# A change to a kernel

A Trainium2 kernel in Tile. Each change is traced through the code before it is run; then its result is given, and at the end why.

## The inputs

From the reference program:

~~~python
D_MODEL = 1024
BATCH = 1
SEQ = 1024
DEPTH = 1
GRID_W = 64
CTX_LEN = 256
D_HY = D_MODEL // 4
D_HG = D_MODEL // 2
D_FN = D_MODEL // 4
D_MIX = D_HY + D_HG + D_FN
HY_ORDER = 2
HY_SHORT_CONV = 3
HY_BANDS = 16
HY_EMB_DIM = 1 + 2 * HY_BANDS
HY_FILTER_HIDDEN = 64
HY_DECAY_TARGET = 1e-2
HY_FAST_DECAY_PCT = 0.3
HY_SLOW_DECAY_PCT = 1.5
D_HY_PROJ = (HY_ORDER + 1) * D_HY
HG_HEAD_DIM = 128
HG_HEADS = D_HG // HG_HEAD_DIM
HG_CHUNK = 64
HG_PROJ = 5 * D_HG
FN_GROUPS = 4
FN_GROUP_DIM = D_FN // FN_GROUPS
D_PROJ = D_HY_PROJ + HG_PROJ + D_FN
N_EXPERTS = 16
N_GROUPS = 4
EXPERTS_PER_GROUP = N_EXPERTS // N_GROUPS
TOP_K = 2
D_EXPERT = 512
N_MOD = 6
RMS_EPS = 1e-6
POS_BASE = 10000.0
kernel_name = "hybrid_hyena_hgrn2_fnet_moe_dit"
~~~

The reference program's inputs, by name, type and shape:

~~~text
x: float32 [1, 1024, 1024]
c: float32 [1, 1024]
ctx: float32 [1, 256, 1024]
c_ctx: float32 [1024]
ada_w: float32 [1, 1024, 6144]
ada_b: float32 [1, 6144]
norm1_g: float32 [1, 1024]
norm2_g: float32 [1, 1024]
w_in: float32 [1, 1024, 3584]
w_out: float32 [1, 1024, 1024]
hy_conv_w: float32 [1, 3, 768]
hy_conv_b: float32 [1, 768]
hy_filt_w1: float32 [1, 33, 64]
hy_filt_b1: float32 [1, 64]
hy_filt_w2: float32 [1, 64, 64]
hy_filt_b2: float32 [1, 64]
hy_filt_w3: float32 [1, 64, 1024]
hy_filt_freq: float32 [1, 64]
hy_bias: float32 [1, 2, 256]
hy_norm_g: float32 [1, 256]
hg_lower_bounds: float32 [1, 2, 512]
hg_norm_g: float32 [1, 512]
fn_w: float32 [1, 4, 64, 64]
fn_b: float32 [1, 256]
fn_norm_g: float32 [1, 256]
router_w: float32 [1024, 16]
router_b: float32 [16]
moe_w_gate: float32 [1, 16, 1024, 512]
moe_w_up: float32 [1, 16, 1024, 512]
moe_w_down: float32 [1, 16, 512, 1024]
final_norm_g: float32 [1024]
~~~

## The kernel

This version passes the check below. Parts that the changes do not touch are left out, as marked.

~~~python
import math
from contextlib import ExitStack
import numpy as np
import concourse.bass as bass
import concourse.tile as tile
from concourse import mybir
F32 = mybir.dt.float32
F32R = mybir.dt.float32r
I32 = mybir.dt.int32
U32 = mybir.dt.uint32
BF = mybir.dt.bfloat16
U8 = mybir.dt.uint8
AF = mybir.ActivationFunctionType
OP = mybir.AluOpType
PS = bass.MemoryType.PSUM
DR = bass.MemoryType.DRAM
P = 128
D = 1024
KD = D // P
H = P // 2
L = 1024
NT = L // P
# ... lines 23 to 37 left out
def hilo(a):
    a = np.asarray(a, np.float64)
    hi = round_hi(a.astype(np.float32))
    lo = round_hi((a - hi.astype(np.float64)).astype(np.float32))
    return hi, lo
def shape_constants():
# ... lines 44 to 61 left out
    t = np.linspace(0, 1, L, dtype=f32)
    w = (f32(2.0 * math.pi) * np.arange(L, dtype=f32) / f32(L)).astype(f32)
# ... lines 64 to 122 left out
LAT = 0.25
# ... lines 124 to 134 left out
class Weave:
    def __init__(self, tc):
        self.tc = tc
        self.clock = dict(pe=0.0, dve=0.0, act=0.0, pool=0.0, dma=0.0)
        self.done = {}
        self.ends = {}
    def load(self, name, us, at=0.0):
        c = self.clock
        c["dma"] = max(c["dma"], at) + us
        self.ends[name] = c["dma"] + 2.0
    def start(self, t):
        kind, *x = t[2]
        if kind == "need":
            return -1.0 if x[0] in self.done else None
        if kind == "pe":
            return max(t[1], self.clock["pe"])
        if kind == "v":
            return max([t[1]] + [self.clock[e] for e, us in x[0].items() if us])
        return t[1] if kind == "bg" else -1.0
    def step(self, t, s, live):
        kind, *x = t[2]
        c = self.clock
        if kind == "pe":
            t[1] = c["pe"] = s + x[0]
        elif kind in ("v", "bg"):
            end = []
            for e, us in x[0].items():
                if us:
                    c[e] = max(c[e], t[1]) + us
                    end.append(c[e])
            end = max(end, default=t[1]) + LAT * len(end)
            if kind == "v":
                t[1] = end
            elif x[1]:
                self.ends[x[1]] = end + x[2]
        elif kind == "load":
            self.load(x[0], x[1], t[1])
        elif kind == "wait":
            t[1] = max(t[1], self.ends[x[0]])
        elif kind == "set":
            self.done[x[0]] = t[1]
        elif kind == "need":
            t[1] = max(t[1], self.done[x[0]])
        elif kind == "call":
            x[0]()
        else:
            assert kind == "spawn"
            self.n += 1
            self.begin(x[0], t[1], live, x[1] if len(x) > 1 else self.n, t[4])
    def more(self, task, lead):
        if not lead:
            return next(task, None)
        with self.tc.high_priority(offset=lead):
            return next(task, None)
    def begin(self, task, at, live, rank, lead):
        r = self.more(task, lead)
        if r is not None:
            live.append([task, at, r, rank, lead])
    def run(self, *tasks, lead=()):
        live = []
        at = max(self.clock[e] for e in ("pe", "dve", "act"))
        for self.n, g in enumerate(tasks):
            self.begin(g, at, live, self.n, lead[self.n] if lead else 0)
        while live:
            s, _, t = min((s, t[3], t) for t in live if (s := self.start(t)) is not None)
            self.step(t, s, live)
            t[2] = self.more(t[0], t[4])
            if t[2] is None:
                live.remove(t)
def V(dve=0.0, act=0.0, pool=0.0):
    return ("v", dict(dve=dve, act=act, pool=pool))
def B(dve=0.0, act=0.0, pool=0.0, name=None, late=0.0):
    return ("bg", dict(dve=dve, act=act, pool=pool), name, late)
def T(us):
    return ("pe", us)
class Kern:
    def __init__(self, tc, io):
        self.tc = tc
        self.nc = tc.nc
        self.io = io
        self.t4 = 2
    def bank(self, p=P, n=512, name="bank"):
        return self.psc.tile([P, 512], F32, tag="bank", name=name)[:p, :n]
    def pbank(self, p=P, n=512, name="pbank"):
        return self.psp.tile([P, 512], F32, tag="bank", name=name)[:p, :n]
    def split(self, hi, lo, src, eng="act", leng="dve"):
        nc = self.nc
        if eng == "act":
            nc.scalar.activation(hi, src, AF.Copy)
# ... lines 224 to 232 stand in the diff
        nc.tensor.matmul(out, lh, rl, start=False, stop=False)
        nc.tensor.matmul(out, ll, rh, start=False, stop=stop)
    def consts(self):
        nc, io, p = self.nc, self.io, self.pp
        self.ident = p.tile([P, P], F32, name="ident")
        nc.sync.dma_start(self.ident, io["ident"])
        self.prm = p.tile([P, NPRM], F32, name="prm")
        nc.sync.dma_start(self.prm, io["prm"])
        self.onesr = p.tile([P, P], F32R, name="onesr")
        self.ones = self.onesr.bitcast(F32)
        nc.vector.tensor_scalar(self.onesr, self.ident, 0.0, 1.0, op0=OP.mult, op1=OP.add)
        self.half = p.tile([P, 1], F32, name="half")
        nc.vector.memset(self.half, 0.5)
        self.hgh = p.tile([P, 4], F32, name="hgh")
        nc.vector.tensor_scalar(self.hgh, self.pcol("hgg", 0, 4), 0.5, None, op0=OP.mult)
        self.s0 = p.tile([P, 2, 4, P], F32, name="s0")
        self.y3 = self.s0.rearrange("p d h v -> p (d h v)")
    def pcol(self, name, i, w=1):
        a, b = PC[name]
        assert a + i + w <= b
        return self.prm[:, a + i : a + i + w]
    def filters(self):
        tc = self.tc
        with tc.tile_pool(name="flo", bufs=1, side="right") as p:
            hh = p.tile([P, 512], F32R, name="hh")
            hl = p.tile([P, 512], F32R, name="hl")
            sdh = p.tile([P, 2, 512], F32R, name="sdh")
            sdl = p.tile([P, 2, 512], F32R, name="sdl")
            with tc.tile_pool(name="mlp", bufs=1, side="right") as q:
                yield from self.filter_mlp(q, hh, hl, sdh, sdl)
            with tc.tile_pool(name="flt", bufs=1, side="right") as q:
                for o in range(2):
                    yield from self.filter_spectra(q, o, hh, hl, sdh, sdl)
    def filter_mlp(self, p, hh, hl, sdh, sdl):
        nc, io = self.nc, self.io
        zt = p.tile([33, L], F32, name="zt")
        nc.sync.dma_start(zt, io["zt"])
        w1 = p.tile([33, 64], F32, name="w1")
        nc.sync.dma_start(w1, io["fw1"])
        w2 = p.tile([P, 64], F32, name="w2")
        fp = p.tile([P, 3], F32, name="fp")
        w3 = p.tile([P, 2, 2, 256], F32, name="w3")
        sides = [slice(0, H), slice(H, P)]
        for t, src in ((fp, io["fprm"]), (w2, io["fw2"]), (w3, io["fw3"].rearrange("p (o d c) -> p o d c", o=2, d=2))):
            for r in sides:
                nc.sync.dma_start(t[r], src)
        fb = p.tile([P, 2], F32, name="fb")
        nc.vector.tensor_scalar(fb, fp[:, 1:3], fp[:, 0:1], None, op0=OP.mult)
        h = None
        for i in range(2):
            yield T(1.8)
            ps = self.bank()
            for f, r in enumerate(sides):
                if i:
                    nc.tensor.matmul(ps[r], w2[r], h[r], start=True, stop=True)
                else:
                    nc.tensor.matmul(ps[r], w1, zt[:, f * 512 : f * 512 + 512], start=True, stop=True)
            if i:
                yield B(3.0, 0.6)
                nc.vector.tensor_scalar(w3, w3, 0.5 / 2048, None, op0=OP.mult)
                sd = p.tile([P, 2, 512], F32, name="sd")
                for o in range(2):
                    nc.vector.tensor_add(sd[:, o, :256], w3[:, o, 0], w3[:, o, 1])
                    nc.vector.tensor_sub(sd[:, o, 256:], w3[:, o, 0], w3[:, o, 1])
                self.split(sdh, sdl, sd)
            yield V(2.5, 1.2)
            a = p.tile([P, 512], F32, name="farg", bufs=2)
            nc.scalar.activation(a, ps, AF.Identity, scale=fp[:, 0:1], bias=fb[:, i : i + 1])
            r = p.tile([P, 512], F32, name="frnd", bufs=2)
            nc.vector.tensor_scalar(r, a, 1.0 / (2.0 * math.pi), MAGIC, op0=OP.mult, op1=OP.add)
            nc.vector.tensor_scalar(r, r, -MAGIC, None, op0=OP.add)
            nc.vector.scalar_tensor_tensor(a, r, -TWO_PI_HI, a, op0=OP.mult, op1=OP.add)
            nc.vector.scalar_tensor_tensor(a, r, -TWO_PI_LO, a, op0=OP.mult, op1=OP.add)
            nc.vector.tensor_scalar(a, a, 3.1415925, -3.1415925, op0=OP.min, op1=OP.max)
            h = p.tile([P, 512], F32, name="fh", bufs=2)
            nc.scalar.activation(h, a, AF.Sin)
        yield V(0.6, 0.6)
        self.split(hh, hl, h)
    def filter_spectra(self, p, o, hh, hl, sdh, sdl):
        nc, io = self.nc, self.io
# ... lines 313 to 318 left out
        for c in range(4):
# ... lines 320 to 340 left out
            if c == 0:
# ... lines 342 to 349 left out
                self.split(r5h, r5l, r5)
            s = p.tile([P, 2, 256], F32, name="fsum", bufs=1)
            nc.vector.tensor_add(s, x, y)
            self.split(ah[:, c], al[:, c], s.rearrange("p s c -> p (s c)"), leng="pool")
# ... lines 354 to 356 left out
            self.split(dh[:, c], dl[:, c], d.rearrange("p s c -> p (s c)"), leng="pool")
        yield ("wait", ("fs", 3))
        for b in range(4):
            th, tl = self.conv_table("fw", b, behind=self.aws[1 + b][3][:, 0, :1] if o == 0 and b < 2 else None)
            half = []
            for par in range(2):
                ps = self.bank()
                for j in range(2):
# ... lines 365 to 368 left out
                    last = par == 1 and j == 1
                    self.mm3(ps, th[:, i0], tl[:, i0], ah[:, c], al[:, c], j == 0, False)
                    self.mm3(ps, th[:, i1], tl[:, i1], dh[:, c], dl[:, c], False, last)
# ... lines 372 to 385 left out
    def conv_table(self, kind, b, at=None, behind=None):
        nc, io = self.nc, self.io
# ... lines 388 to 396 left out
    def ada_cond(self):
        nc, io, p = self.nc, self.io, self.pp
# ... lines 399 to 402 left out
        nc.scalar.activation(self.cs[:, :, 0:2], cc, AF.Silu)
# ... lines 404 to 406 left out
        nc, io = self.nc, self.io
        ps = self.bank(name="adaps")
# ... lines 409 to 461 left out
        nc, io = self.nc, self.io
# ... lines 463 to 499 left out
    def norm1_load(self, src, g0, gn, which):
        nc, p = self.nc, self.nrm
        ss = p.tile([P, 4], F32, name="ss", bufs=2)
        xs = []
        for i in range(gn):
            t = g0 + i
            if which == 0:
# ... lines 507 to 510 left out
            else:
                xt = p.tile([P, D], F32, name="xt", bufs=2)
                nc.sync.dma_start(xt, src[t * P : t * P + P])
            if which == 0:
# ... lines 515 to 524 left out
            xs.append(xt)
        yield V(1.0, 0.5)
        r = self.rstd(p, ss[:, :gn], D, "n1")
        return xs, r
    def norm1_out(self, xs, r, g0, gn, hi, lo, which):
        nc, p = self.nc, self.nrm
        yield V(0.65 * gn)
        for i in range(gn):
            nc.vector.tensor_scalar(xs[i], xs[i], r[:, i : i + 1], None, op0=OP.mult)
        w = gn * P
        for k in range(KD):
            yield T(0.08 * gn)
            ps = self.bank(P, w, name="trps")
            for i in range(gn):
                nc.tensor.transpose(ps[:, i * P : i * P + P], xs[i][:, k * P : k * P + P], self.ident)
            yield B(0.85, 0.85)
            v = p.tile([P, w], F32, name="hv", bufs=2)
            nc.scalar.activation(
                v, ps, AF.Identity, scale=self.scale1[:, k, which : which + 1], bias=self.shift[:, k, which : which + 1]
            )
            dst = slice(g0 * P, g0 * P + w)
            self.split(hi[:, k, dst], lo[:, k, dst], v, eng="act" if k % 2 else "dve")
    def hx_tiles(self):
        self.hxh, self.hxl = (self.hx.tile([P, KD, L], F32R, tag=f"hx{i}", name="hx") for i in range(2))
        return self.hxh, self.hxl
    def norm1(self, src, n, tiles, which):
        groups = []
        for g0 in range(0, n // P, 4):
            gn = min(4, n // P - g0)
            xs, r = yield from self.norm1_load(src, g0, gn, which)
            groups.append((xs, r, g0, gn))
        yield ("need", "mod")
        hi, lo = tiles()
        for xs, r, g0, gn in groups:
            yield from self.norm1_out(xs, r, g0, gn, hi, lo, which)
    def load_w(self, ct, leng="dve"):
# ... lines 561 to 565 left out
        self.split(wh, wl, raw, leng=leng)
        return wh, wl
    def w_cost(self, ct, leng="dve"):
        return B(1.2 if leng == "dve" else 0.0, 1.0, 2.3 if leng == "pool" else 0.0, name=("w", ct), late=3.5)
# ... lines 570 to 572 left out
    def proj(self, ct, after=None, leng="dve"):
# ... lines 574 to 591 left out
    def hyena_in(self, ct, after, pool, tag, leng="dve"):
# ... lines 593 to 595 left out
        out = pool.tile([P, L], F32, tag=tag, name="u", bufs=1)
# ... lines 597 to 615 left out
    def conv_fwd(self, o, u, p, gh, gl):
# ... lines 617 to 629 left out
        r5 = p.tile([1, 256], F32, tag="be", name="r5", bufs=2)
        nc.vector.tensor_scalar(r5, pr, math.sqrt(2.0), None, op0=OP.mult)
        self.split(u5h, u5l, r5)
        dh = p.tile([P, 4, 512], F32R, name="dh", bufs=1)
        dl = p.tile([P, 4, 512], F32R, name="dl", bufs=1)
        for c in range(4):
# ... lines 636 to 643 left out
            self.split(dh[:, c], dl[:, c], ps)
        yield ("wait", "cf")
        for b in range(4):
# ... lines 647 to 650 left out
            for par in range(2):
                ps = self.bank(name="fwps")
                for i in range(2):
                    yield T(0.7)
                    cs = slice(i * 256, i * 256 + 256)
                    for j in range(2):
                        c = 2 * par + j
                        ti = (2 * par + i) * 2 + j
                        last = j == 1 and not (par == 0 and i == 0)
                        self.mm3(ps[:, cs], th[:, ti], tl[:, ti], dh[:, c, cs], dl[:, c, cs], j == 0, last)
# ... lines 661 to 680 left out
            e = p.tile([P, L], F32, tag="t4", name="py", bufs=self.t4)[:, :512]
# ... lines 682 to 690 left out
            self.split(gh[:, b].rearrange("p a c -> p (a c)"), gl[:, b].rearrange("p a c -> p (a c)"), g.rearrange("p a c -> p (a c)"))
    def conv_inv(self, o, gh, gl, out, p):
        nc = self.nc
        late = []
        for i in range(2):
            t = p.tile([P, 2, 1024], F32R, tag=f"d{'hl'[i]}", name="ivtab", bufs=1)
            late.append(self.conv_table("iv", 2 + i, [t[:, 0], t[:, 1]]))
        yield ("wait", "cg")
        for par in range(2):
            tabs = late if par else [self.tabs.pop(0) for i in range(2)]
# ... lines 701 to 716 left out
                be = p.tile([P, 256], F32, name="be", bufs=2)
# ... lines 718 to 726 left out
    def chan_rstd(self, pool, ys, d, tag="t4", eps=EPS):
        nc = self.nc
        sq = []
        yield V(0, 1.0 * len(ys))
        for y in ys:
            q = pool.tile([P, L], F32, tag=tag, name="sq", bufs=self.t4)
# ... lines 733 to 748 left out
        self.split(rh, rl, r, "dve")
# ... lines 750 to 766 left out
    def hyena(self):
        nc, p = self.nc, self.hyp
        v = [p.tile([P, L], F32, name=f"v{ch}") for ch in range(2)]
# ... lines 770 to 775 left out
        for o in range(2):
            x = []
            yield from self.conv_fwd(o, v, p, gh, gl)
            y = [p.tile([P, L], F32, tag="t4", name="cy", bufs=self.t4) for ch in range(2)]
            for ch in range(2):
                yield ("need", f"u{2 + 2 * o + ch}")
                t = p.tile([P, L], F32, tag="t4", name="cx", bufs=self.t4)
# ... lines 783 to 797 left out
        nc, io, p = self.nc, self.io, self.fnp
# ... lines 799 to 818 left out
    def proj_out(self, cts, after=None):
        for n, ct in enumerate(cts):
# ... lines 821 to 823 left out
            x = self.wu.tile([P, L], F32, tag="u", name="zout", bufs=1)
# ... lines 825 to 828 left out
    def fnet(self):
        nc, io, p = self.nc, self.io, self.fnp
        fz = [p.tile([P, L], F32, name=f"fz{ch}") for ch in range(2)]
# ... lines 832 to 851 left out
        self.split(u5h, u5l, r5)
        for c in range(4):
# ... lines 854 to 865 left out
            self.split(zh[c // 2][:, c % 2], zl[c // 2][:, c % 2], ps)
        ys = []
        yield ("wait", "fz")
        for d in range(2):
            q = []
            for s in range(2):
                for par in range(2):
# ... lines 873 to 875 left out
                    for j in range(2):
                        c = 2 * par + j
                        t = 2 * par + s
                        last = j == 1 and not (s == 0 and par == 0)
                        self.mm3(ps, zh[par][:, j, cs], zl[par][:, j, cs], th[:, t, j], tl[:, t, j], j == 0, last)
# ... lines 881 to 902 left out
            ys.append(y)
        yield ("wait", "fy")
        r = yield from self.chan_rstd(p, [halves(x) for x in ys], 256)
        yield V(2.8)
        for d in range(2):
            for f in range(2):
                x = ys[d][:, f * 512 : f * 512 + 512]
                nc.vector.scalar_tensor_tensor(x, x, self.pcol("fng", d), r[f], op0=OP.mult, op1=OP.mult)
            nc.sync.dma_start(self.ydr[6 + d], ys[d])
# ... lines 912 to 922 left out
    def value_w(self):
        nc = self.nc
        for k in range(0, KD, 2):
# ... lines 926 to 929 left out
            for i in range(2):
                wh = self.wv.tile([P, 512], F32R, name=f"wih{k + i}")
                wl = self.wv.tile([P, 512], F32R, name=f"wil{k + i}")
                self.split(wh, wl, raw[:, 512 * i : 512 * i + 512])
                self.wvs.append((wh, wl))
    def values(self, hi, lo, n, out):
        for t in range(n):
            ps = self.pbank(name="vps")
            c = slice(t * P, t * P + P)
            for k in range(KD):
                yield T(0.65)
                wh, wl = self.wvs[k]
                self.mm3(ps, hi[:, k, c], lo[:, k, c], wh, wl, k == 0, k == KD - 1)
            yield B(0, 0.5)
            self.nc.scalar.activation(out[:, t], ps, AF.Copy)
    def ctx_states(self, p):
# ... lines 946 to 948 left out
        on = p.tile([P, LC], F32, name="on")
        nc.vector.memset(on, 1.0)
        order = [10 + 4 * d + h for h in range(4) for d in range(2)]
        late = None
        for h in range(4):
# ... lines 954 to 981 left out
            if late is not None:
                yield from self.ctx_state(p, v, *late)
            late = (h, k)
        yield from self.ctx_state(p, v, *late)
# ... lines 986 to 989 left out
        ps = self.bank(P, 2 * LC, name="kcps")
# ... lines 991 to 1003 left out
    def hg_setup(self):
        nc, p, io = self.nc, self.hgv, self.io
        self.mk = p.tile([P, L], BF, name="mk")
# ... lines 1007 to 1013 left out
    def head_in(self, heads):
# ... lines 1015 to 1023 left out
        for kind, h, ct in SEQ:
# ... lines 1025 to 1039 left out
            if kind == "k":
# ... lines 1041 to 1045 left out
                else:
                    yield ("need", f"lf{self.nlf}")
                    yield B(0, 1.0)
                    x = self.ptp.tile([P, L], F32, name="lf", bufs=1)
# ... lines 1050 to 1053 left out
            else:
                if early:
# ... lines 1056 to 1058 left out
                    t, z = self.ptp.tile([P, L], F32, name="lf", bufs=1), halves(x)
                else:
                    yield V(0, 1.0)
                    t = x = (self.hgs[h % 2] if kind == "q" else self.ptp).tile([P, L], F32, name=kind, bufs=1)
# ... lines 1063 to 1077 left out
    def load_z(self, kind, h, ct):
        d = kind == "k" and ct >= 14
        pool = self.hgs[h % 2] if kind == "q" or d else self.ptp
        x = pool.tile([P, L], F32, tag="q" if d else "lf" if kind == "k" else kind, name="z", bufs=1)
        self.nc.sync.dma_start(x, self.zdr[ct])
        return x
    def forget(self, r, d, x, z, pool, flag):
        nc = self.nc
        vec = nc.vector
        nm = pool.tile([P, 2, L], F32, name=f"nm{d}")
# ... lines 1088 to 1092 left out
        if d == 0:
            r["ks"] = pool.tile([P, L], F32, name="ks")
# ... lines 1095 to 1102 left out
        if d == 0:
            vec.tensor_tensor_scan(b, self.mk, n, 0.0, op0=OP.mult, op1=OP.subtract)
        else:
            vec.tensor_tensor_scan(b[:, ::-1], self.mk, n[:, ::-1], 0.0, op0=OP.mult, op1=OP.subtract)
# ... lines 1107 to 1109 left out
        vec.tensor_tensor(n3[:, :, here], b3[:, :, prev], x3[:, :, here], op=OP.subtract)
# ... lines 1111 to 1118 left out
    def head(self, h):
# ... lines 1120 to 1124 left out
        def t4(name):
            return p.tile([P, L], F32, tag="t4", name=name, bufs=self.t4)
# ... lines 1127 to 1129 left out
        def view(x, at, *dims):
            x = x.rearrange("p a t -> p (a t)")
            return bass.AP(x.tensor, x.offset + at, [x.ap[0], *dims])
        def level_exp(hh):
            ee = p.tile([P, 2, L], F32, name="ee", bufs=EEB)
            blocks = [2 * hh, L // (2 * hh)]
            for d, (at, other, mid) in enumerate(((0, L + hh, L + hh - 1), (hh, L - hh, L + hh))):
                two = [[other, 2], blocks, [1, hh]]
                vec.tensor_tensor(
                    view(ee, at, *two), view(nms[d], at, *two), view(nms[d], mid, [0, 2], blocks, [0, hh]), op=OP.subtract
# ... lines 1140 to 1151 left out
        for d, (nm, e) in enumerate(zip(nms, (127, 0))):
# ... lines 1153 to 1155 left out
            vec.tensor_tensor(ch(kd), ch(n), ch(b)[:, :, e : e + 1].to_broadcast([P, NT, P]), op=OP.subtract)
# ... lines 1157 to 1188 left out
        late = None
        scs = t4("scs")
        for i, f in ((i, f) for i in range(8) for f in range(2)):
# ... lines 1192 to 1202 left out
            if late is not None and f == 0:
                yield B(0.4)
                late()
                late = None
# ... lines 1207 to 1236 left out
            else:
                m = {4: 0, 2: 1, 1: 2, 0: 3}[hh]
                def late(ps=ps, m=m):
                    vec.copy_predicated(strip, self.lvm[:, m, None, :].to_broadcast([P, NT, 32]), ps.rearrange("p (c t) -> p c t", t=32))
        yield B(1.6, name="sc")
        late()
# ... lines 1243 to 1276 left out
    def bcast_row(self, pool, src, name):
        t = pool.tile([P, D], F32, name=name, bufs=1)
        self.nc.sync.dma_start(t, src.to_broadcast([P, D]))
        return t
    def out_w(self, i, k):
# ... lines 1282 to 1284 left out
        for f in range(2):
# ... lines 1286 to 1289 left out
            self.split(h[:, c], l[:, c], raw)
        return h, l
    def out_y(self, ks, c):
# ... lines 1293 to 1300 left out
        self.split(h[:, :n], l[:, :n], raw[:, :n])
        if n == 3:
            self.split(h[:, 3], l[:, 3], self.y3[:, c])
        return h, l
    def mix(self, part):
# ... lines 1306 to 1316 left out
        ys = []
        def ahead(t):
            ys.append(self.out_y(ks, slice(t * P, t * P + P)))
# ... lines 1320 to 1329 left out
        for t in range(NT):
            x = self.xr[t]
            for f in range(2):
                c = slice(f * 512, f * 512 + 512)
                ps = self.pbank(name="mxps")
                for i in range(4):
                    yield T(0.65)
                    self.mm3(ps, ys[t][0][:, i], ys[t][1][:, i], w[i][0][:, c], w[i][1][:, c], i == 0, i == 3)
# ... lines 1338 to 1345 left out
    def router_setup(self):
# ... lines 1347 to 1360 left out
        ps = self.bank(P, NE, name="lbps")
# ... lines 1362 to 1367 left out
        vec.tensor_reduce(
            self.four, self.ident.rearrange("p (g e) -> p e g", g=4)[:, :NE], axis=mybir.AxisListType.X, op=OP.add
        )
    def norm2_setup(self):
        nc, io, p, q = self.nc, self.io, self.mxp, self.nm
        def row(src, pool, tag, bufs=1):
            t = pool.tile([P, D], F32, tag=tag, name="row", bufs=bufs)
            nc.sync.dma_start(t, src.to_broadcast([P, D]))
# ... lines 1376 to 1381 left out
    def norm2(self, t, x):
# ... lines 1383 to 1387 left out
        rows = slice(t * P, t * P + P)
        nc.sync.dma_start(self.x1dr[rows], x)
# ... lines 1390 to 1422 left out
        q.dma_start(self.h2dr[rows], x)
        yield T(0.8)
        ps = self.bank(P, P, name="lgps")
# ... lines 1426 to 1432 left out
        ps = self.bank(P, NE, name="lgps")
        nc.tensor.matmul(ps, lt, self.four, start=True, stop=True)
# ... lines 1435 to 1437 left out
    def route(self):
# ... lines 1439 to 1447 left out
        vec.tensor_reduce(mx, lg, axis=X, op=OP.max)
        pr = tl("pr", NT, NE)
        vec.tensor_tensor(pr, lg, bc(mx[:, :, None], NT, NE), op=OP.subtract)
        nc.scalar.activation(pr, pr, AF.Exp)
        sm = tl("sm", NT)
        vec.tensor_reduce(sm, pr, axis=X, op=OP.add)
# ... lines 1454 to 1458 left out
        hi, lo = tl("hi", NT * 4, 2), tl("lo", NT * 4, 2)
        vec.tensor_tensor(hi, s4[:, :, 0::2], s4[:, :, 1::2], op=OP.max)
        vec.tensor_tensor(lo, s4[:, :, 0::2], s4[:, :, 1::2], op=OP.min)
        t1, t2, t3 = (tl(f"t{i}", NT * 4) for i in range(3))
        vec.tensor_tensor(t2, hi[:, :, 0], hi[:, :, 1], op=OP.min)
        vec.tensor_tensor(t3, lo[:, :, 0], lo[:, :, 1], op=OP.max)
        vec.tensor_tensor(t1, hi[:, :, 0], hi[:, :, 1], op=OP.max)
# ... lines 1466 to 1468 left out
        def places(x):
# ... lines 1470 to 1475 left out
            vec.tensor_reduce(r, c, axis=X, op=OP.add)
# ... lines 1477 to 1480 left out
        sg = tl("sg", NT, 4)
        vec.tensor_reduce(sg, sel.rearrange("p t (g j) -> p t j g", j=4), axis=X, op=OP.add)
        m = tl("m", NE, NT)
        two = places(sg)
# ... lines 1485 to 1504 left out
    def route_w(self):
# ... lines 1506 to 1509 left out
        vec.tensor_reduce(tot, w.rearrange("p e t -> p t e"), axis=mybir.AxisListType.X, op=OP.add)
# ... lines 1511 to 1513 left out
        for i in range(3):
            vec.tensor_copy(tg[:, :, :, 2 + i], w)
            if i < 2:
                vec.tensor_tensor(w, w, tg[:, :, :, 2 + i], op=OP.subtract)
    def route_setup(self):
# ... lines 1519 to 1537 left out
        it = dict(allow_small_or_imprecise_dtypes=True)
# ... lines 1539 to 1542 left out
    def work_list(self):
        nc, p = self.nc, self.rt
        vec, X = nc.vector, mybir.AxisListType.X
        it = dict(allow_small_or_imprecise_dtypes=True)
# ... lines 1547 to 1555 left out
        vec.tensor_reduce(nb, c, axis=X, op=OP.add)
        vec.tensor_tensor_scan(cum, self.ones[:, :NE], nb, 0.0, op0=OP.mult, op1=OP.add)
        vec.tensor_tensor(prev, cum, nb, op=OP.subtract)
# ... lines 1559 to 1561 left out
        vec.tensor_reduce(r, a[:, :, : NE - 1], axis=X, op=OP.add)
# ... lines 1563 to 1565 left out
        m = self.mask
        vec.tensor_copy(m[:, :, 0], a[:, :, 0])
        vec.tensor_tensor(m[:, :, 1:], a[:, :, 1:], a[:, :, : NE - 1], op=OP.subtract)
        vec.tensor_tensor(a, m, prev[:, None, :].to_broadcast([P, NE, NE]), op=OP.mult)
        vec.tensor_reduce(r, a, axis=X, op=OP.add)
        off = self.off
        vec.scalar_tensor_tensor(off, kk, 1.0, r, op0=OP.add, op1=OP.subtract)
        vec.tensor_tensor(r, kk, cum[:, NE - 1 :].to_broadcast([P, NE]), op=OP.is_lt)
        vec.scalar_tensor_tensor(off, off, -float(P), r, op0=OP.mult, op1=OP.mult)
    def slots(self, rm):
        sh = [P, NT, P]
        self.nc.vector.tensor_tensor(self.pm, self.iota[:, None, :].to_broadcast(sh), rm[:, :, None].to_broadcast(sh), op=OP.is_equal)
    def item_slots(self, w):
        vec, p = self.nc.vector, self.mp
        if w < NE - 1:
            self.slots(self.rmb[:, w])
            return self.tg[:, w]
        k = w - NE + 1
        e = bass.ds(self.value(self.ek[0:1, k : k + 1], [mybir.EngineType.DVE, mybir.EngineType.Activation], NE - 1), 1)
        r = p.tile([P, NT], BF, name="rmk")
        vec.tensor_scalar(r, self.rm[:, e].rearrange("p e t -> p (e t)"), self.off[:, k : k + 1], None, op0=OP.add)
        self.slots(r)
        self.nc.scalar.activation(self.tgk[:, :, 2:], self.tg[:, e, :, 2:].rearrange("p e t c -> p (e t) c"), AF.Copy)
        return self.tgk
    def pick(self, tg, out, what=(0, 5)):
        nc, p = self.nc, self.mp
        vec = nc.vector
        lo, hi = what
        ps = self.mbank(hi - lo, "pkps")
        for c in range(NT):
            nc.tensor.matmul(ps, self.pm[:, c], tg[:, c, lo:hi], start=c == 0, stop=c == NT - 1)
        ix, gw = out
        if lo == 0:
            t = p.tile([P, 1], F32, name="pkt")
            vec.tensor_scalar(t, ps[:, 1:2], 128.0, 2048.0, op0=OP.mult, op1=OP.add)
            vec.tensor_tensor(ix, t, ps[:, 0:1], op=OP.add)
        if hi == 5:
            vec.tensor_reduce(gw, ps[:, 2 - lo :], axis=mybir.AxisListType.X, op=OP.add)
    def gather(self, g, ix, src=None):
        self.nc.gpsimd.indirect_dma_start(
            out=self.xg[g], out_offset=None, in_=self.h2dr if src is None else src, in_offset=bass.IndirectOffsetOnAxis(ap=ix, axis=0), bounds_check=L - 1, oob_is_err=False
        )
    def mbank(self, n, name):
        return self.psm.tile([P, 512], F32, tag="misc", name=name, bufs=2)[:, :n]
    def moe_x(self, b, f):
        nc = self.nc
        ps = self.mbank(512, "xtps")
        for k in range(4):
            kk = 4 * f + k
            nc.tensor.transpose(ps[:, k * P : k * P + P], self.xg[b][:, kk * P : kk * P + P], self.ident)
        w = self.xt[b][:, 4 * f : 4 * f + 4].rearrange("p k i (t a) -> p k i a t", a=2)
        self.split(w[:, :, 0], w[:, :, 1], ps.rearrange("p (k a t) -> p k a t", k=4, a=2))
    def value(self, x, engines, top):
        _, (n,) = self.nc.values_load_multi_w_load_instructions(x, engines=engines, min_val=0, max_val=top)
        return n
    def loads(self, end):
        nc, io = self.nc, self.io
        while self.loaded < end:
            w, i = divmod(self.loaded, 12)
            if w < NE - 1:
                gu, dn = io["gu"][w], io["dn"][w]
            else:
                k = w - NE + 1
                if k not in self.which:
                    self.which[k] = self.value(self.ek[0:1, k : k + 1], [mybir.EngineType.SP], NE - 1)
                gu, dn = (io[x][bass.ds(self.which[k], 1)].rearrange("e i p d -> (e i) p d") for x in ("gu", "dn"))
            nc.sync.dma_start(self.raw[self.loaded % NR], gu[i] if i < 8 else dn[i - 8])
            self.loaded += 1
    def pieces(self, end):
        while self.done < end:
            g = self.done
            self.split(*self.parts[g % NS], self.raw[g % NR])
            self.done += 1
            self.loads(min(g + 1 + NR, self.cap))
    def item(self, w, end=False, hint=None):
        nc, p, io = self.nc, self.mp, self.io
        rows, gate = self.pk[w % 3]
        xt, ht = self.xt[w % 2], self.ht
        follow = not end
        more = follow and w + 2 < 2 * NE - 1
# ... lines 1646 to 1668 stand in the diff
                wh, wl = weights(4 * h + j)
                for i in range(2):
                    k, c = 2 * j + i, slice(i * 512, i * 512 + 512)
# ... lines 1672 to 1679 stand in the diff
            if hint:
                self.tc.mark_branch_hint_location(*hint, engines=ENGINES)
                hint = None
        ps = [self.psm.tile([P, 512], F32, tag="dn", name="dnps", bufs=2) for f in range(2)]
        for k in range(4):
            wh, wl = weights(8 + k)
            for f in range(2):
                c = slice(f * 512, f * 512 + 512)
                self.mm3(ps[f], ht[:, k, 0], ht[:, k, 1], wh[:, c], wl[:, c], k == 0, k == 3)
            if k == 1:
                if follow:
                    self.moe_x((w + 1) % 2, 0)
                turn(1)
                if follow:
# ... lines 1694 to 1703 stand in the diff
            nc.vector.scalar_tensor_tensor(y, ps[f], gate, self.m5[:, c], op0=OP.mult, op1=OP.mult)
            if end:
# ... lines 1706 to 1726 stand in the diff
        self.ht = p.tile([P, 4, 2, P], F32R, name="ht")
        self.pm = p.tile([P, NT, P], BF, name="pm")
        self.xg = [p.tile([P, D], F32, name=f"xg{b}") for b in range(2)] + [self.y3]
# ... lines 1730 to 1735 stand in the diff
        nc.gpsimd.tensor_copy(self.tgk[:, :, :2], self.tg[:, 0, :, :2])
        self.pk = [
            (p.tile([P, 1], I32, name=f"ix{i}"), p.tile([P, 1], F32, name=f"gw{i}"))
            for i in range(3)
        ]
    def moe(self):
        nc, pk = self.nc, self.pk
        self.pick(self.item_slots(0), pk[0], (0, 2))
        self.gather(0, pk[0][0])
        self.route_w()
        self.pick(self.tg[:, 0], pk[0], (2, 5))
# ... lines 1747 to 1752 stand in the diff
        for t, row in ((self.m5, self.mods[0:1, 3 * D : 4 * D]), (self.fg, self.io["fg"])):
            nc.gpsimd.tensor_copy(t[:, :1], self.xg[1][:, :1])
            nc.sync.dma_start(t, row.to_broadcast([P, D]))
        for w in range(NE - 1):
            if w == 1:
                self.work_list()
            if w == NE - 3:
                self.n = self.value(self.nx, mybir.ALL_ENGINES, NE - 1)
            self.item(w, hint=("list0", self.n < 1) if w == NE - 2 else None)
        self.rest(0)
    def rest(self, k):
        w = NE - 1 + k
# ... lines 1765 to 1773 stand in the diff
    def final_load(self, g):
        xs = []
        for t in range(NT):
            x = self.raw[(g + t) % NR]
# ... lines 1778 to 1783 stand in the diff
        for i, x in enumerate(xs):
            nc.scalar.activation(junk, x, AF.Square, accum_out=ss[:, i : i + 1])
        r = self.rstd(p, ss, D, "nf")
        for i, x in enumerate(xs):
            nc.vector.scalar_tensor_tensor(x, x, r[:, i : i + 1], self.fg, op0=OP.mult, op1=OP.mult)
    def final(self, xs, t):
        self.final_norm(xs, self.xg[2])
        for i, x in enumerate(xs):
            self.nc.sync.dma_start(self.io["out"][(t + i) * P : (t + i + 1) * P], x)
def body(tc, io):
    nc = tc.nc
    with ExitStack() as ctx:
        def pool(name, side=None, es=ctx, **kw):
            return es.enter_context(tc.tile_pool(name=name, bufs=1, side=side, **kw))
        K = Kern(tc, io)
        W = K.weave = Weave(tc)
        K.side = "right"
        K.pp = pool("pp")
        K.small = pool("small")
        mps = ExitStack()
        K.psc = mps.enter_context(tc.tile_pool(name="psc", bufs=4, space=PS))
        K.psp = mps.enter_context(tc.tile_pool(name="psp", bufs=4, space=PS))
        dr = ctx.enter_context(tc.tile_pool(name="dr", bufs=1, space=DR))
        K.kdr = dr.tile([2, 4, P, 1024], F32, name="kdr")
        K.xdr = dr.tile([L, D], F32, name="xdr")
        K.x1dr = dr.tile([L, D], F32, name="x1dr")
        K.h2dr = dr.tile([L, D], F32, name="h2dr")
        K.udr = dr.tile([6, P, L], F32, name="udr")
        K.zdr = dr.tile([28, P, L], F32, name="zdr")
        K.zout = set()
        K.ydr = dr.tile([KD, P, L], F32, name="ydr")
        K.mods = dr.tile([1, 4 * D], F32, name="mods")
        K.wq, K.zq = {}, {}
        K.consts()
        left, right = ExitStack(), ExitStack()
        hx = pool("hx", es=left)
        K.hx = hx
        early, tabs, wu = ExitStack(), ExitStack(), ExitStack()
        K.nrm = pool("nrm", es=early)
        K.adap = pool("adap", es=early)
        K.tabp = pool("tab", "right", tabs)
        K.alt = K.tabp.tile([1, 512], F32R, name="alt")
        nc.gpsimd.dma_start(K.alt, io["alt"])
        K.ada_cond()
        filters = begun(K.filters())
        K.aws, K.xts = [], []
        for n in range(16):
            K.ada_load(n // 4, n % 4)
            if n == 3:
                K.pos_tables()
            if n in XAT:
                K.x_load(XAT.index(n))
        for t in range(len(XAT), NT):
            K.x_load(t)
        K.lg = K.small.tile([P, NT, NE], F32, name="lg")
        def first():
            yield from K.ada_first()
            yield ("set", "mod")
        def open_w():
            early.close()
            K.wp = pool("wp", es=left)
            K.wu = pool("wu", es=wu)
        def shorts(cts, after):
            for ct in cts:
                yield from K.hyena_in(ct, ct + 1 if ct < 5 else after, K.wu, "u")
        def hidden():
            yield from K.norm1(io["x"], L, K.hx_tiles, 0)
            yield ("call", open_w)
            yield from shorts(range(3), None)
        W.run(first(), hidden(), filters, lead=(0, 0, LEAD))
        K.t4 = 4
        with ExitStack() as es:
            K.hyp = pool("hyp", "right", es)
            def projs():
                yield from shorts(range(3, 6), 26)
                yield from K.proj_out((26, 27, *LATER[0]))
            W.run(K.hyena(), projs())
        tabs.close()
        W.run(K.proj_out(LATER[1]))
        K.hgv = pool("hgv", "right", right)
# ... lines 1864 to 1897 left out
        mx, rt, n2, es, mp = ExitStack(), ExitStack(), ExitStack(), ExitStack(), ExitStack()
# ... lines 1899 to 1901 left out
        def open_moe():
# ... lines 1903 to 1908 left out
            K.which, K.done, K.loaded = {}, 0, 0
            K.rt = pool("rt", "right", rt)
            K.nm = pool("nm", "right", n2)
        def ins():
# ... lines 1913 to 1921 left out
        W.run(outs(), ins(), K.router_setup())
# ... lines 1923 to 1934 left out
def lay_out(i):
# ... lines 1936 to 1959 left out
    return dict(
# ... lines 1961 to 1980 left out
        gu=c(np.stack([gate, up], 5).transpose(0, 4, 1, 3, 2, 5, 6).reshape(NE, KD, P, D)),
# ... lines 1982 to 1985 left out
def kernel(**inputs):
# ... lines 1987 to 1989 left out
    arrays, io = {}, {}
    for name, a in lay_out(inputs).items():
        a = np.ascontiguousarray(a)
        arrays[f"in_{name}_dram"] = a
        io[name] = nc.dram_tensor(f"in_{name}_dram", a.shape, mybir.dt.from_np(a.dtype), kind="ExternalInput").ap()
    io["out"] = nc.dram_tensor("out_0_dram", (L, D), F32, kind="ExternalOutput").ap()
# ... lines 1996 to 1998 left out
    return np.asarray(r.results[0]["out_0_dram"]).reshape(1, L, D)
~~~

## The check

Each version is built for the chip and then run in the instruction-level simulator with its race detector on. The run must end, and the outputs must be finite and agree with the reference within bounds. A version can fail by a data race, a semaphore race, a deadlock, NaN or inf, wrong values, a read of memory that it has not written, or a refusal by the build. The simulator fills memory that was never written with NaN and refuses most reads of bytes that still belong to an earlier tile. Tile gives a tile its slot at its first write; tiles of one tag take their slots in the order in which the code first writes them, while other ready work may be reordered; a deadlock over slots is found when the kernel is built.

## Change 1, to the kernel above

~~~diff
--- before.py
+++ after.py
@@ -224,9 +224,8 @@
         else:
             nc.vector.tensor_copy(hi, src)
         if leng == "dve":
-            nc.vector.tensor_sub(lo, src, hi)
-        else:
-            nc.gpsimd.tensor_tensor(lo, src, hi, op=OP.subtract)
+            return nc.vector.tensor_sub(lo, src, hi)
+        return nc.gpsimd.tensor_tensor(lo, src, hi, op=OP.subtract)
     def mm3(self, out, lh, ll, rh, rl, start, stop):
         nc = self.nc
         nc.tensor.matmul(out, lh, rh, start=start, stop=False)
@@ -1646,23 +1645,31 @@
         self.cap = 12 * (w + 1) if end else max(12 * (NE - 1), 12 * (w + 2))
         if end:
             xs = self.final_load(12 * w + 12)
+        if self.late:
+            self.late()
+            self.late = None
         hid = {}
         def weights(j):
             self.pieces(min(12 * w + j + 1 + AHEAD, self.cap))
             return self.parts[(12 * w + j) % NS]
         def chain(h, z):
             sg = p.tile([P, 256], F32, name="sgm")
-            a = nc.scalar.activation(sg, z[:, :256], AF.Silu)
+            nc.scalar.activation(sg, z[:, :256], AF.Silu)
             hm = p.tile([P, 256], F32, name="hm")
-            b = nc.vector.tensor_mul(hm, sg, z[:, 256:])
+            nc.vector.tensor_mul(hm, sg, z[:, 256:])
             hid[h] = hm
-            return a, b
         def turn(h):
             ps = self.mbank(256, "hmps")
             for c in range(2):
                 nc.tensor.transpose(ps[:, c * P : c * P + P], hid[h][:, c * P : c * P + P], self.ident)
             x = ht[:, 2 * h : 2 * h + 2].rearrange("p c i (a t) -> p c i t a", a=2)
-            self.split(x[:, :, 0], x[:, :, 1], ps.rearrange("p (c t a) -> p c t a", c=2, a=2))
+            last = self.split(x[:, :, 0], x[:, :, 1], ps.rearrange("p (c t a) -> p c t a", c=2, a=2))
+            if end:
+                with self.tc.issue_after(last.ins):
+                    self.final(xs[4 * h : 4 * h + 4], 4 * h)
+                    if h:
+                        self.final_norm([self.xg[(w + 1) % 2]], self.xg[2])
+                        self.final_rows(self.pk[(w - 1) % 3][0], self.xg[(w + 1) % 2])
         for h in range(2):
             gu = self.psm.tile([P, 512], F32, tag="gu", name="gups", bufs=4)
             for j in range(4):
@@ -1672,8 +1679,9 @@
                     self.mm3(gu, xt[:, k, 0], xt[:, k, 1], wh[:, c], wl[:, c], k == 0, k == KD - 1)
                 if h == 1 and j == 1:
                     turn(0)
-            sg, hm = chain(h, gu)
+            chain(h, gu)
             if end and h == 0:
+                self.gather((w + 1) % 2, self.pk[(w - 1) % 3][0], self.x1dr)
                 self.gather(w % 2, rows, self.x1dr)
             if more and h == 0:
                 tg = self.item_slots(w + 2)
@@ -1694,10 +1702,7 @@
                     self.moe_x((w + 1) % 2, 1)
                 if more:
                     self.pick(tg, self.pk[(w + 2) % 3])
-            if end and k % 2:
-                with self.tc.issue_after(sg.ins), self.tc.issue_after(hm.ins):
-                    self.final(xs[2 * k - 2 : 2 * k + 2], 2 * k - 2)
-        ys = p.tile([P, D], F32, name="ym", bufs=2)
+        ys = self.ym[w % 2]
         for f in range(2):
             c = slice(f * 512, f * 512 + 512)
             y = ys[:, c]
@@ -1706,21 +1711,21 @@
                 nc.vector.tensor_add(y, y, self.xg[w % 2][:, c])
         if end:
             self.final_norm([ys], self.xg[w % 2])
-            nc.gpsimd.indirect_dma_start(
-                out=io["out"], out_offset=bass.IndirectOffsetOnAxis(ap=rows, axis=0), in_=ys, in_offset=None, bounds_check=L - 1, oob_is_err=False
-            )
+            self.final_rows(rows, ys)
             return
         if more:
             self.gather(w % 2, self.pk[(w + 2) % 3][0])
-        nc.gpsimd.indirect_dma_start(
-            out=self.x1dr,
-            out_offset=bass.IndirectOffsetOnAxis(ap=rows, axis=0),
-            in_=ys,
-            in_offset=None,
-            bounds_check=L - 1,
-            oob_is_err=False,
-            compute_op=OP.add,
-        )
+        def late():
+            nc.gpsimd.indirect_dma_start(
+                out=self.x1dr,
+                out_offset=bass.IndirectOffsetOnAxis(ap=rows, axis=0),
+                in_=ys,
+                in_offset=None,
+                bounds_check=L - 1,
+                oob_is_err=False,
+                compute_op=OP.add,
+            )
+        self.late = late
     def moe_setup(self):
         nc, p = self.nc, self.mp
         self.parts = [[p.tile([P, D], F32R, name=f"w{q}{i}") for q in ("hi", "lo")] for i in range(NS)]
@@ -1730,6 +1735,7 @@
         self.xt = [p.tile([P, KD, 2, P], F32R, name=f"x{b}") for b in range(2)]
         for x in self.xg[:2]:
             nc.scalar.activation(x.rearrange("p (k t) -> p k t", t=P), self.ones[:, None].to_broadcast([P, KD, P]), AF.Copy, scale=0.0)
+        self.ym = [p.tile([P, D], F32, name=f"ym{b}") for b in range(2)]
         self.m5 = p.tile([P, D], F32, name="m5")
         self.fg = p.tile([P, D], F32, name="fg")
         self.tgk = p.tile([P, NT, 5], BF, name="tgk")
@@ -1747,6 +1753,7 @@
         self.pick(self.item_slots(1), pk[1])
         self.gather(1, pk[1][0])
         self.cap = 12 * NE
+        self.late = None
         self.pieces(AHEAD)
         for f in range(2):
             self.moe_x(0, f)
@@ -1765,9 +1772,9 @@
         if k == NE - 1:
             return self.item(w, True)
         with self.tc.If(self.n < k + 1, label=f"list{k}") as last:
-            kept = dict(self.which), self.done, self.loaded
+            kept = dict(self.which), self.done, self.loaded, self.late
             self.item(w, True)
-            self.which, self.done, self.loaded = kept
+            self.which, self.done, self.loaded, self.late = kept
         with last.Else():
             self.item(w, hint=(f"list{k + 1}", self.n < k + 2) if k < NE - 2 else None)
             self.rest(k + 1)
@@ -1778,6 +1785,10 @@
             self.nc.sync.dma_start(x, self.x1dr[t * P : t * P + P])
             xs.append(x)
         return xs
+    def final_rows(self, rows, x):
+        self.nc.gpsimd.indirect_dma_start(
+            out=self.io["out"], out_offset=bass.IndirectOffsetOnAxis(ap=rows, axis=0), in_=x, in_offset=None, bounds_check=L - 1, oob_is_err=False
+        )
     def final_norm(self, xs, junk):
         nc, p = self.nc, self.mp
         ss = p.tile([P, 4], F32, name="fss", bufs=2)[:, : len(xs)]
~~~

### Trace

1. Hunks in order.
- `split` now returns its last instruction (DVE `tensor_sub` or Pool subtract).
- `item` start: runs a pending `self.late()` after `final_load`, which touches `x1dr`.
- `chain` stops returning its instructions.
- `turn`, when `end`: runs `final(xs[4*h:4*h+4], 4*h)` and, for h=1, normalises `xg[(w+1)%2]` and scatters it with `pk[(w-1)%3][0]`. DVE work is queued behind `last.ins`.
- After `chain(0)` at the end item: an extra gather from `x1dr` into `xg[(w+1)%2]`.
- The old `final` at k=1 and k=3 goes; `ys` becomes `self.ym[w%2]`.
- The accumulating scatter moves into closure `late`.
- `moe_setup` makes `ym0` and `ym1`; `moe` sets `self.late = None`; `rest` saves and restores it; `final_rows` is new.

2. Names. Is `self.late` set before the first `item`? `moe` sets it before `self.pieces(AHEAD)`, and the item loop follows. `self.ym` comes from `moe_setup`, beside `xg` and `pk`, which `moe` already uses. `final_rows` is a method whose arguments match both calls. `last.ins`: the old code took `.ins` from `nc.vector.tensor_mul`, and `split` with default `leng="dve"` now returns `nc.vector.tensor_sub`, a Vector instruction as well. In `turn`, `xs` is read only under `if end`, where it was assigned before the closure is called.

3. Closure contents. `late` captures `rows` and `ys` as locals of one call of `item`.
- Item 0: ys = ym0, rows = pk[0]. Item 1 first runs late(0), then uses ym1 and pk[1], and picks item 3 into pk[3%3]=pk[0].
- Does that pick overwrite indices still needed by late(0)? late(0) is traced at the top of item 1 and the pick later, so the write of `ix0` is a write after a tracked read.
- Item 2 runs late(1), then writes ym0. The read of ym0 by late(0) was traced in item 1, so this too is a tracked write after read.
- Middle, item 14: late(13) reads ym1 and pk[1]; item 14 writes ym0 and picks 16 into pk[1]. The same order holds.

4. Does the order of pool tiles change? Formerly tag `ym` had bufs=2, that is 2 × 4096 bytes; now there are two tiles of 4096 bytes. No growth. Both are first written in items 0 and 1, outside any If, so no slot begins inside a branch.

5. Branches. At k=0, w=15, `kept` holds late(14). The If side runs `item(15, True)`, which issues late(14) and clears it; the restore puts late(14) back, and the Else side's `item(15)` issues it once there. Exactly one of the two sides executes. Item 15 then leaves late(15) for `rest(1)`. Last, k=15, w=30: item 29 left late(29), and `item(30, True)` issues it. No contribution is dropped or doubled.

6. Now the end item, with w=15. `final_load(12*w+12)` reads all rows of `x1dr` before late(14). Contributions 0..13 are in, since late(13) ran at the top of item 14. Contribution 14 is missing from `xs`. Is each row of item 14 repaired? After `chain(0)` the code runs `self.gather((w + 1) % 2, self.pk[(w - 1) % 3][0], self.x1dr)`, i.e. xg[0] with pk[2]. Item 14 had rows pk[14%3]=pk[2]. Item 14 itself picked item 16 into pk[1], and the end item has `more` false, so pk[2] still belongs to item 14. The gather is traced after late(14), so it reads x1 with contributions 0..14. The norm and `final_rows` then overwrite those output rows.

7. What of a token in both item 14 and item 15? Its row is first written by `final`, then by the item-14 `final_rows` without contribution 15. The second gather, `self.gather(w % 2, rows, self.x1dr)`, also follows late(14), has `tensor_add` with y, and its `final_rows` is traced last. The last writer carries everything. A token only in item 15 is handled the same way.

8. DMA ordering. The Trainium skill's DMA page states that DMAs on one queue are not ordered for a dependent access, and that an accumulating DMA loses another write landing between its read and write. So three pairs matter: `final_load` reads against late(14), late(14) against two gathers, and `final_rows` against `final_rows` or `final` writes. `x1dr` is a Tile DRAM tile, and Tile tracks read and write hazards and emits the completion waits. `out` is an external tensor; the unmodified version already needed a Sync-queue write ordered before a Pool scatter on it, and the dependency hook works on tensor accesses. The new pair on `out` is Pool after Pool, and the tracker treats DMAs as their own processors, so a wait is still due; between the two scatters also lies the norm of `ys`.

9. xg[0] at the end item. Earlier uses: item 14 issued the gather for item 16 into xg[14%2]=xg[0]. At end nothing transposes it, since `moe_x((w+1)%2, ...)` is under `follow`. The new gather is a tracked overwrite. Slots with an index of 2048 or more are skipped by `bounds_check=L - 1`; they keep item-16 rows, older rows, or the zeros from `moe_setup`. All are written and finite, and the same indices skip them in `final_rows`. A zero row meets the norm's rstd, and with `RMS_EPS` in the reference an infinite result would need eps absent. The body of `rstd` is left out. For w=30 the buffer is xg[1], with pk[29%3]=pk[2], item 29's rows; item 29 had `more` false and wrote no pk.

10. Junk buffers. `final_norm([xg[(w+1)%2]], self.xg[2])` uses `y3` for the squares, a different buffer from its input. The last norm uses xg[w%2], already consumed by `tensor_add`. Its writes are ordered after those reads.

11. Moved `final`. turn(0) is called at h=1, j=1 and turn(1) at k=1 of the down loop; slices 0:4 and 4:8 match rows 0..511 and 512..1023. Can `xs` slots collide with unsplit raw pieces? `final_load` keeps its place and its index base, and later loads are capped at 12*(w+1). The consumers moved earlier or stay after the loads, so the collision question is unchanged by this edit. In turn(0) the x1 gather of item 14 is already traced, in the h=0 pass.

12. Could the ordering edges deadlock? `issue_after(last.ins)` adds edges from later Vector instructions to an earlier one only. `fss` has bufs=2 and now four uses: the third waits for the first's DVE readers, which depend on loads and on turn(0)'s split, neither depending on the third. `hm` with one buffer: turn(0) transposes hid[0] before `chain(1)` writes again. `misc` keeps two buffers and gains no user. No cycle appears.

13. Engine legality. `final_rows` is the former Pool scatter with fp32 SBUF data. The gather has the form already used. No new PSUM operand exists, and no Pool access to PSUM.

14. Weighing. The riskiest new access is the early `final_load`, taken without item w-1. It is closed by the gather traced after `self.late()` and by the scatter order on `out`. What remains is the unseen `rstd` tiles and the tracking of `out`. The forecast is a pass.

Verdict before the run: it passes the check (chance of passing: 87 in 100).

### Result

The version passed the check. It also gave the right result on a Trainium2 chip.

## Why change 1 passed

A near version deadlocked:

~~~text
DeadlockException: Deadlock detected!
Tile ym_11217 (needed by I-11020, BassTileConditionalBlock from kernel.py::1773) is waiting for a slot of tag 'ym' (without tag= or offset=, a tile's tag is its name) of pool 'mp' (bufs=2); all of that tag's slots are held by ym_10585, ym_11014.
If the tiles on a line above must be live at the same time, raise bufs= for their tag or give some of them another tag.
  line 2006, in kernel: with tile.TileContext(nc) as tc:
~~~

From that version to this one:

~~~diff
--- before.py
+++ after.py
@@ -1703,5 +1703,5 @@
                 if more:
                     self.pick(tg, self.pk[(w + 2) % 3])
-        ys = p.tile([P, D], F32, name="ym", bufs=2)
+        ys = self.ym[w % 2]
         for f in range(2):
             c = slice(f * 512, f * 512 + 512)
@@ -1736,4 +1736,5 @@
         for x in self.xg[:2]:
             nc.scalar.activation(x.rearrange("p (k t) -> p k t", t=P), self.ones[:, None].to_broadcast([P, KD, P]), AF.Copy, scale=0.0)
+        self.ym = [p.tile([P, D], F32, name=f"ym{b}") for b in range(2)]
         self.m5 = p.tile([P, D], F32, name="m5")
         self.fg = p.tile([P, D], F32, name="fg")
~~~

The easiest place to break was the life of `ys`. The accumulating scatter now sits in `late`, so item w's `ys` is still to be read when the next item starts. For w = 14 to 28 that read is traced in both sides of `with self.tc.If(self.n < k + 1, label=f"list{k}") as last:`, because `kept` restores `self.late` for the Else side.

In this version `ys = self.ym[w % 2]` takes one of two tiles made in `moe_setup` and first written in items 0 and 1, outside any If. No branch asks for a new slot for `ys`. Reuse of a buffer is ordered as a write after the scatter's read, and `self.late()` precedes the next item's write.

The near version had `ys = p.tile([P, D], F32, name="ym", bufs=2)`, a new tile per item. Its message says that ym_11217, needed by the conditional block I-11020, waits while ym_10585 and ym_11014 hold both slots. The block is likely the second If, in the Else side of the first, with ym_10585 from item 14, ym_11014 from item 15 and ym_11217 from an item inside. Item 14's tile is read on both sides of the first If and stays held until that If is over, item 15's tile cannot be released before the second If, which reads it, and that block cannot start without a slot. The message does not say why ym_10585 was still held.

The rule comes from the message and from Tile's scheduling of an If as one unit.

The trace in hindsight. The forecast was right. Step 4 holds the deciding fact, "so no slot begins inside a branch", but it is noted beside a space sum and never tied to the deferred scatter. Step 12 looks for a cycle without asking about `ym`, and step 14 ranks the early `final_load` first, so the real risk was closed only in passing.



The result settles, for the inputs run, the ordering of the writes to `out` in step 8, the stale rows in step 9 and the raw-slot question in step 11. Step 9 leaned on the unseen body of `rstd`. Steps 8 and 14 assumed that writes to `out` are tracked, and step 11 could not see `NR`. The chip gave the right result too.

To carry over. When a tile's last read is deferred past the item that made it and into both sides of a Tile If, check where each tile of that tag takes its slot and whether the block must obtain one while earlier tiles still wait to be read inside it.
